# A change to a kernel

A Trainium2 kernel in raw Bass. Each change is traced through the code before it is run; then its result is given, and at the end why.

## The inputs

From the reference program:

~~~python
D_MODEL = 1024
BATCH = 1
SEQ = 512
DEPTH = 1
D_PLE = 256
HEAD_DIM = 64
ROPE_DIM = HEAD_DIM // 4
ROPE_THETA = 500000.0
N_HEADS_A = 8
N_HEADS_B = 8
WIDTH_A = N_HEADS_A * HEAD_DIM
WIDTH_B = N_HEADS_B * HEAD_DIM
N_IDX_HEADS = 8
IDX_DIM = 64
TOPK_MAX = 256
Q_BLOCK = 128
EPS = 1e-6
NEG = -1e30
SPLITS = (WIDTH_A, HEAD_DIM, HEAD_DIM, WIDTH_A,
          N_IDX_HEADS * IDX_DIM, IDX_DIM, N_IDX_HEADS,
          WIDTH_B, WIDTH_B, WIDTH_B, N_HEADS_B, WIDTH_B)
D_IN = sum(SPLITS)
DEPTH_2 = 2
GRID_W = 64
CTX_LEN = 256
D_MIX = D_MODEL
BRANCH_W = D_MIX // 2
A_HEADS = 8
A_QK = BRANCH_W // (2 * A_HEADS)
A_V = 2 * A_QK
CONV_W = 3
C_HEADS = 8
C_HEAD_DIM = BRANCH_W // C_HEADS
NA_KH = 8
NA_KW = 16
D_GROUPS = 8
D_GROUP_W = BRANCH_W // D_GROUPS
ROPE_BASE = 10000.0
N_EVEN = (DEPTH_2 + 1) // 2
N_ODD = DEPTH_2 // 2
EVEN_IN = 8 * BRANCH_W
ODD_IN = 6 * BRANCH_W
_drawn_inputs = setup_inputs
def setup_inputs(seed=0):
    out = dict(first_inputs(seed))
    for name, value in second_inputs(seed + 1).items():
        if name != "x":
            out[name + "_2"] = value
    return out
def setup_inputs(seed=0):
    import zlib
    import numpy as np
    out = dict(_drawn_inputs(seed))
    spreads = {}
    factors = {'g_post': 13.034,
     'g_ple': 17.108,
     'lam_a_2': 64.0,
     'subln_a_2': 34.301,
     'rpb_c_2': 38.17,
     'b_mod_2': 7.485,
     'norm_pre_2': 2.787,
     'norm_post_2': 3.896}
    for name, (base, spread) in spreads.items():
        noise = np.random.default_rng([zlib.crc32(name.encode()), seed]).standard_normal(out[name].shape)
        drawn = base * np.exp(spread * noise) if base else spread * noise
        out[name] = __import__('jax').numpy.asarray(drawn.astype(out[name].dtype))
    for name, factor in factors.items():
        out[name] = (out[name] * factor).astype(out[name].dtype)
    return out
~~~

## The kernel

This version passes the check below. Parts that the changes do not touch are left out, as marked.

~~~python
from contextlib import ExitStack
import numpy as np
import concourse.bass as bass
from concourse import mybir
F32 = mybir.dt.float32
F32R = mybir.dt.float32r
ALU = mybir.AluOpType
ACT = mybir.ActivationFunctionType
AX = mybir.AxisListType
P = 128
S = 512
L = 256
D = 1024
NK = D // P
ST = S // P
LT = L // P
# ... lines 17 to 24 left out
ROOM = 4
# ... lines 26 to 40 left out
WINDOW = 256
# ... lines 42 to 46 left out
UNITS = {}
_n = 0
for _name, _k in STREAM:
    UNITS[_name] = list(range(_n, _n + _k))
    _n += _k
N_UNITS = _n
GRANULES = []
# ... lines 54 to 182 left out
        self.tiles, self.keys, self.maps, self.wide = tiles, keys, maps, wide
# ... lines 184 to 192 left out
def build(nc, dram, out):
    with ExitStack() as ctx:
        def sb(name, shape, dt=F32):
# ... lines 196 to 199 left out
        XH, XL = (sb(n, [P, NK, S], F32R) for n in ("x_high", "x_low"))
        CH, CL = (sb(n, [P, NK, L], F32R) for n in ("ctx_high", "ctx_low"))
# ... lines 202 to 204 left out
        BH, BL = (sb(n, [P, 4, S], F32R) for n in ("b_high", "b_low"))
# ... lines 206 to 212 left out
        TAB = sb("tables_sb", [P, 2, S])
# ... lines 214 to 220 left out
        MA = sb("merge_a", [P, NK, S])
# ... lines 222 to 226 left out
        AR = sb("arena", [P, AR_COLS])
        W_AR = nc.alloc_sbuf_tensor_at("w_spare", [P, 2, 512], dtype=F32R, offset=nc.sbuf_base - 4 * AR_COLS + 4 * 3072)
        CHA, CLA = (t[:, :, :].rearrange("p (a two) n -> p a (two n)", two=2) for t in (CH, CL))
# ... lines 230 to 248 left out
        def sig(name):
            if name not in named:
                named[name] = sem(name)
            return named[name]
        def tile_in(t):
            return sig(f"x_in{t}" if t < ST else f"ctx_in{t - ST}")
        before, begun, tile_norm = {}, {}, {}
# ... lines 256 to 289 left out
        fed, ended = {"i": [], "ab": [], "n": [], "e": []}, {}
# ... lines 291 to 295 left out
        def consumed(eng, key):
            b, n = fills[key]
            eng.wait_ge(bank_free[b], n + 1)
# ... lines 299 to 312 left out
        ATT = {
# ... lines 314 to 322 left out
        def prep_of(name, pr):
            return PREPS[name] + pr
        def query_place(p):
            return QM[:, p % 4, 0, :], QM[:, p % 4, 1, :]
# ... lines 327 to 331 left out
        INDEX = [(pr, t, hh) for pr in range(HEADS // 2) for t in range(1, ST) for hh in range(2)]
# ... lines 333 to 335 left out
        EVEN = [(x, pr, t, hh) for pr in range(HEADS // 2) for x, n in ((False, LT), (True, ST))
# ... lines 337 to 356 left out
        A_QI = arena(7712, 4, S)
        A_SCW = arena(7712, 3, S)
        A_SC = arena(9760, 3, S)
# ... lines 360 to 367 left out
        ROPE_A = ([("keys", A_KF[:, 0, :], K_SWAPPED)]
                  + [(c, q[:, j, :], A_SWAPPED[:, j, :]) for c, q in (("qi", A_QI), ("qa", A_QA)) for j in range(4)])
# ... lines 370 to 382 left out
        G_CX = arena(9216, LT, D)
        G_X3N = [MA[:, 0:2, :].rearrange("p a n -> p (a n)"), arena(5120, D), TAB.rearrange("p a n -> p (a n)"),
                 MA[:, 2:4, :].rearrange("p a n -> p (a n)")]
        rows_of = lambda tiles: [tiles[:, t, :] for t in range(tiles.shape[1])]
        G_T = arena(8192, 4, S)
        E_Q = arena(0, 4, S + L)
        E_V = arena(3072, LT + ST, 512)
# ... lines 390 to 419 left out
        E_O = arena(6144, ST + LT, D)
# ... lines 421 to 423 left out
        N_V = arena(2048, ST + LT, 512)
        N_B = arena(5120, 9, WINDOW)
# ... lines 426 to 441 left out
        PAIR_BIAS = lambda h: N_B[:, 4 * (h % 2):4 * (h % 2) + 4, :].rearrange("p t n -> p (t n)")
# ... lines 443 to 445 left out
        def _(pe):
# ... lines 447 to 454 left out
            def open_two(key, b):
                open_bank(key, b)
                if count[b + 1]:
                    pe.wait_ge(bank_free[b + 1], count[b + 1])
                tied[b + 1] = (bank_free[b], count[b])
# ... lines 460 to 466 stand in the diff
                return open_bank(key, pool[0][n % len(pool[0])])
            def fills_bank(mm, key):
                mm.then_inc(bank_full[fills[key][0]], 1)
            used, tied, unit_read = [0], {}, set()
            by_k = lambda hi, lo, n: [(hi[:, k, :], lo[:, k, :]) for k in range(n)]
            X, C, B, CA = (by_k(*p) for p in ((XH, XL, NK), (CH, CL, NK), (BH, BL, 4), (CHA, CLA, 4)))
            split = lambda name: lambda k: pe.wait_ge(sig(name), k + 1)
            turned = lambda name: lambda k: consumed(pe, (name, k))
            due = []
            def tiles(chunk, k, x, c=None, part="xc"):
                units, spec = UNITS[chunk], SPEC[chunk]
                u = units[k]
                pe.wait_ge(w_hi, u + 1)
                pe.wait_ge(w_lo, u + 1)
                wh, wl = PLACE[u]
                mine = [i for i, s in enumerate(spec) if s[0][-1] in part or ("x" in part and s[0][-1] != "c")]
                gives_back = part == "xc" or u in unit_read
                unit_read.add(u)
                for i in mine:
                    kind, j, a, b = spec[i]
                    n_tiles = 2 if chunk in NARROW else len(spec)
                    key, kk = (chunk, i % n_tiles), k * len(spec) // n_tiles + i // n_tiles
                    first, last = kk == 0, kk == len(units) * len(spec) // n_tiles - 1
                    acc = next_bank(key) if first else BANK[fills[key][0]]
                    hi, lo = (c if kind.endswith("c") else x)[kk]
                    if kind == "fc":
                        one, two = slice(a, a + P), slice(a + P, b)
                        for n, (w, r) in enumerate(((wh, hi), (wh, lo), (wl, hi))):
                            pe.matmul(acc[:, 0:L], w[:, one], r, start=(first and n == 0), stop=False)
                        passes = ((wh[:, two], hi), (wh[:, two], lo), (wl[:, two], hi))
                        o = acc[:, L:2 * L]
                    elif kind == "f":
                        passes = ((wh[:, a:b], hi), (wh[:, a:b], lo), (wl[:, a:b], hi))
                        o = acc[0:b - a, :]
                    else:
                        rows = slice(P * j, P * j + P)
                        passes = ((hi[:, rows], wh[:, a:b]), (hi[:, rows], wl[:, a:b]),
                                  (lo[:, rows], wh[:, a:b]))
                        o = acc[:, 0:b - a]
                    for n, (l, r) in enumerate(passes):
                        mm = pe.matmul(o, l, r, start=(first and n == 0 and kind != "fc"),
                                       stop=(last and n == len(passes) - 1))
                    if last:
                        fills_bank(mm, key)
                        bk, n = fills[key]
                        if i == mine[-1] and gives_back:
                            unit_done[u] = (bank_full[bk], n + 1)
                    elif i == mine[-1] and gives_back:
                        used[0] += 1
                        mm.then_inc(w_used, 1)
                        unit_done[u] = (w_used, used[0])
                    yield
            def slim(chunk):
                units = UNITS[chunk]
                for part, x in enumerate((X, C)):
                    key = (chunk, part)
                    acc = open_bank(key, 6 + part)
                    for k in range(NK):
# ... lines 525 to 531 left out
                        for n, (l, r) in enumerate(((wh, hi), (wh, lo), (wl, hi))):
                            mm = pe.matmul(o, l, r, start=k == 0 and n == 0, stop=k == NK - 1 and n == 2)
                        if k == NK - 1:
# ... lines 535 to 543 left out
            def unit(chunk, k, x, c=None, part="xc"):
                for _ in tiles(chunk, k, x, c, part):
                    pass
            def stream(*chunks):
                for chunk in chunks:
                    for k in range(len(UNITS[chunk])):
                        yield from tiles(chunk, k, X)
            def feed(phase, pieces, n):
                before = set(unit_done)
                for _ in range(n):
                    next(pieces, None)
                new = set(unit_done) - before
                fed[phase].append(max(new) if new else (fed[phase] or [-1])[-1])
                for chunk, units in UNITS.items():
                    if units[-1] in new:
                        ended[chunk] = (phase, len(fed[phase]) - 1)
                while closed:
                    closed_at[closed.pop(0)] = (phase, len(fed[phase]) - 1)
            def modulate(layer, i, half):
                g = GRANULE["m", (layer, i), half]
                pe.wait_ge(raw_in[g % 2], 16 * (g // 2 + 1))
                key = (f"mod{layer}_{i}", 0)
# ... lines 566 to 595 left out
            def gemm(chunk, x, c=None, ready=None, midway=None, part="xc"):
                n = len(UNITS[chunk])
                for k in range(n):
                    if ready:
                        ready(k)
                    unit(chunk, k, x, c, part)
                    if chunk in GUEST and k in (1, 5):
                        modulate(*GUEST[chunk], int(k > 1))
                    if k == min(3, n - 2):
                        turn_due()
                    if k == 5 and midway:
                        midway()
                if chunk in GUEST and GUEST[chunk][1] < 4:
                    due.append(GUEST[chunk])
# ... lines 610 to 637 left out
            def turns(name, tiles, src, ks):
                for k in ks:
                    acc = next_bank((name, k))
                    for t in range(tiles):
                        mm = pe.transpose(acc[:, P * t:P * t + P], src[t][:, P * k:P * k + P], ident)
                    fills_bank(mm, (name, k))
            def turn_pairs(name, src, pairs=range(NK // 2)):
                for p in pairs:
                    acc = next_bank((name, p))
                    for k in range(2):
                        for t in range(LT):
# ... lines 649 to 651 left out
            def score_pair(keys, banks, prep, t, kh, kl, more=()):
                pe.wait_ge(sig("qm"), prep + 1)
                qh, ql = (q[:, P * t:P * t + P] for q in query_place(prep))
                accs = [open_bank(key, bank)[:, 0:kh.shape[-1]] for key, bank in zip(keys, banks)]
# ... lines 656 to 665 left out
            accs = [next_bank(("xT", k)) for k in range(NK)]
            for t in range(ST):
                pe.wait_ge(sig("xn"), t + 1)
                for k in range(NK):
# ... lines 670 to 672 left out
            gemm("keys", X, ready=turned("xT"))
            gemm("qi", X)
            unit("qa", 0, X)
            unit("qa", 1, X)
# ... lines 677 to 684 left out
            for k in range(2, NK):
                unit("qa", k, X)
            pe.wait_ge(sig("ki_split"), 2)
            pool[0] = UPPER
            pieces, n_pieces = stream("qb", "kb"), 2 * 4 * NK
            for first in range(0, len(INDEX), 4):
                for i in (first, first + 2):
                    pr, t, _ = INDEX[i]
                    w = P * (t + 1)
                    b = (i + 2) % 4
                    score_pair([("i", i), ("i", i + 1)], (b, b + 1), prep_of("i", pr), t,
# ... lines 696 to 700 left out
            gemm("ga", X)
            pool[0] = (5, 6, 7, 4, 2, 3)
            gemm("gb", X)
            pool[0] = (0, 1, 2, 3, 5, 6)
            gemm("vb", X)
            def score_both(s):
# ... lines 707 to 719 left out
                accs = score_pair(keys, (s % 3, (s + 1) % 3), prep_of(name, pr), t, kh, kl, more=name == "b")
# ... lines 721 to 727 left out
            def turn_both(s):
# ... lines 729 to 732 left out
                for kt in range(ATT[name].tile(i) + 1):
                    mm = pe.transpose(acc[:, P * kt:P * kt + P], A_P[:, i % 4, P * kt:P * kt + P], ident)
                fills_bank(mm, key)
            def values_both(n):
                name, d = BOTH_DUOS[n]
# ... lines 738 to 743 stand in the diff
                    for hh in range(2):
                        head = 2 * pr + hh
                        v = A_VW[:, kt, 0:64] if name == "a" else A_VB[:, kt, 64 * head:64 * head + 64]
# ... lines 747 to 754 stand in the diff
                if s >= 8 and s % 2 == 0:
                    values_both((s - 8) // 2)
                if s < len(BOTH) and s % 2 == 0:
# ... lines 758 to 763 left out
            gemm("mb0", X)
            gemm("mb1", X)
            gemm("ba0", B, ready=split("oa_lo"))
            gemm("ba1", B)
            gemm("bb0", CA, ready=split("ob_lo"))
# ... lines 769 to 773 left out
            gemm("bb1", CA, ready=turn_input)
            gemm("wo0", X, ready=split("mrg_lo"))
            by_tiles("wo1", X)
            gemm("ple0", B, ready=turned("pT"))
            gemm("ple1", B)
            def behind(name, src, turning, summing, done):
                def ready(k):
                    if k in (1, 2):
                        pool[0] = turning
                        turns(name, ST, src, range(2 * k + 2, 2 * k + 4))
                        pool[0] = summing
                    done(k)
                return ready
# ... lines 787 to 790 left out
            gemm("pg0", X, ready=behind("x1T", rows_of(M_X), (4, 5), pool[0], turned("x1T")))
            pe.wait_ge(sig("cn"), LT)
# ... lines 793 to 800 left out
            by_tiles("pg1", X, last_pair)
            def gate_rows(layer, parts=(4, 5)):
                for i in parts:
                    consumed(pe, (f"mod{layer}_{i}", 0))
# ... lines 805 to 809 left out
            pe.wait_ge(sig("cT_lo"), NK // 2)
            pool[0] = (5, 7)
            for k in range(NK):
                unit("e_q", k, X, C, "c")
            pool[0] = (4, 6)
            for k in range(4):
                unit("e_k", k, X, C, "c")
# ... lines 817 to 820 left out
            for k in range(4, NK):
                unit("e_k", k, X, C, "c")
            pool[0] = (5, 7, 1, 2)
            gemm("e_q", X, C, ready=behind("x2T", G_XN, (3, 0), pool[0], split("x2T_lo")), part="x")
            pool[0] = (3, 0, 4, 6)
            gemm("e_k", X, C, part="x")
            for k in range(NK):
                pool[0] = (5, 7, 1, 2, 4, 6)
                unit("e_v", k, X, C)
# ... lines 830 to 843 left out
            def turn_even(s, c):
# ... lines 845 to 847 left out
                for kt in range(c, min(keys_of(s) // P, c + 4)):
                    mm = pe.transpose(acc[:, P * (kt - c):P * (kt - c) + P], map_place(s, 0)[:, P * kt:P * kt + P], ident)
                fills_bank(mm, key)
            def values_even(d):
# ... lines 852 to 855 left out
                if d == 0:
                    for i in range(ST + LT):
# ... lines 858 to 860 left out
                for kt in range(n):
                    for hh in range(2):
                        head = 2 * pr + hh
                        mm = pe.matmul(acc[64 * hh:64 * hh + 64, 0:P], E_V[:, kt, 64 * head:64 * head + 64],
                                       E_PT[:, 2 * (d % 2) + hh, P * kt:P * kt + P], start=kt == 0, stop=kt == n - 1)
# ... lines 866 to 883 left out
            unit("gc", 0, X, C)
            turn_even(n - 3, 4)
            unit("gc", 1, X, C)
            turn_even(n - 2, 0)
            values_even(n // 2 - 2)
            unit("gc", 2, X, C)
            turn_even(n - 2, 4)
            unit("gc", 3, X, C)
            turn_even(n - 1, 0)
            unit("gc", 4, X, C)
            turn_even(n - 1, 4)
            for k in range(5, NK):
                unit("gc", k, X, C)
                if k == 5:
                    values_even(n // 2 - 1)
                if k >= 5:
                    for i in range(2 * (k - 5), 2 * (k - 5) + 2):
                        pe.wait_ge(sig("sq"), i + 1)
# ... lines 902 to 911 stand in the diff
                    gate_rows(0, (5,))
# ... lines 913 to 951 stand in the diff
                keys = [("n", "S", 2 * d + hh) for hh in range(2)]
                accs = [open_bank(key, 2 * (d % 2) + hh) for hh, key in enumerate(keys)]
                qh, ql = (q[:, P * t:P * t + P] for q in query_place(prep_of("n", pr)))
# ... lines 955 to 964 left out
                qm_last[prep_of("n", pr)] = keys[-1]
# ... lines 966 to 973 left out
                    mm = pe.transpose(acc[:, P * n:P * n + P], p[:, P * n:P * n + P], ident)
                fills_bank(mm, key)
            def values_near(d):
# ... lines 977 to 982 stand in the diff
                acc = open_bank(key, 5)
                for n, v in enumerate(near_values(t)):
                    for hh in range(2):
# ... lines 986 to 1002 left out
            gemm("ud", X)
            gate_rows(1)
            gemm("dft", B, ready=turned("ud"))
# ... lines 1006 to 1011 left out
            mixed = [(KH[:, k, 0:S], KL[:, k, 0:S]) for k in range(4)] + X[4:]
            gemm("oo0", mixed, ready=split("nix_lo"))
            for t in range(ST):
                rows = slice(P * t, P * t + P)
                acc = next_bank(("oo1", t))
                for k, u in enumerate(UNITS["oo1"]):
# ... lines 1018 to 1021 left out
                    for n, (l, w) in enumerate(((hi, wh), (hi, wl), (lo, wh))):
                        mm = pe.matmul(acc[:, :], l[:, rows], w, start=k == 0 and n == 0, stop=k == NK - 1 and n == 2)
# ... lines 1024 to 1027 left out
        def _(pool):
            def low_weights(first, last):
                for u in range(first, last + 1):
# ... lines 1031 to 1034 left out
                    pool.tensor_tensor(PLACE[u][1], RAW[:, g % 2, u % 4, :],
                                       PLACE[u][0].bitcast(F32), ALU.subtract).then_inc(w_lo, 1)
            def low_query(name, pr):
                p = prep_of(name, pr)
                high, out = query_place(p)
                pool.wait_ge(sig("qm_hi"), p + 1)
                pool.wait_ge(sig("qm"), p)
                pool.tensor_tensor(out, QUERIES[name][:, pr, :], high.bitcast(F32), ALU.subtract).then_inc(sig("qm"), 1)
            at = UNITS["gb"][-1] + ROOM
            low_weights(0, at - 1)
            low_query("a", 0)
            low_weights(at, UNITS["vb"][-1] + ROOM - 1)
            at = UNITS["vb"][-1] + ROOM
            for s in range(len(BOTH)):
# ... lines 1049 to 1051 left out
                if s:
                    low_weights(at, fed["ab"][s - 1] + ROOM)
                    at = max(at, fed["ab"][s - 1] + ROOM + 1)
# ... lines 1055 to 1063 left out
            last = UNITS["n_v"][-1] + ROOM - 1
            low_weights(at, UNITS["n_v"][1])
            low_query("n", 0)
            low_weights(UNITS["n_v"][2], last)
            at = last + 1
            for s in range(ATT["n"].steps):
                if s % 8 == 2 and s // 8 < 3:
                    low_query("n", s // 8 + 1)
                if s:
                    low_weights(at, fed["n"][s - 1] + ROOM)
                    at = max(at, fed["n"][s - 1] + ROOM + 1)
# ... lines 1075 to 1077 left out
        def _(sp):
# ... lines 1079 to 1137 left out
            for g in range(N_GRANULES):
# ... lines 1139 to 1166 left out
                elif g >= 2:
                    _, mod, half = GRANULES[g - 2]
# ... lines 1169 to 1181 left out
        def _(act):
            at = [0]
            def high(upto):
                while at[0] <= min(upto, N_UNITS - 1):
                    u = at[0]
                    g = granule_of(u)
                    if u % 4 == 0:
                        act.wait_ge(raw_in[g % 2], 16 * (g // 2 + 1))
                    if before_in_place[u] is not None:
                        act.wait_ge(*unit_done[before_in_place[u]])
                    act.copy(PLACE[u][0], RAW[:, g % 2, u % 4, :]).then_inc(w_hi, 1)
                    at[0] += 1
            def ahead(chunk):
                high(UNITS[chunk][-1] + ROOM - 1)
            def link(ins):
                n = act_step[0] = act_step[0] + 1
                ins.then_inc(sig("act_step"), 1)
                act.wait_ge(sig("act_step"), n)
            act_step = [0]
            def rms(name, n, src, ready, junk, c=SSQ, each=False):
                squares_summed, b = stage("squares_summed", name, n)
                for t in range(n):
                    ready(t)
# ... lines 1205 to 1224 left out
            def guest_rows(mod):
                layer, i = mod
                key = (f"mod{layer}_{i}", 0)
# ... lines 1228 to 1242 left out
            def prep(name, pr, q):
                p = prep_of(name, pr)
                if place_before(name, p) is not None:
                    filled(act, qm_last[place_before(name, p)])
                act.copy(query_place(p)[0], q).then_inc(sig("qm_hi"), 1)
# ... lines 1248 to 1256 left out
            for k in range(NK):
                if k < ROOM:
# ... lines 1259 to 1274 left out
            link(act.activation(W1, Z, ACT.Abs))
# ... lines 1276 to 1281 left out
            for hh in range(2):
                act.copy(CT[64 * hh:64 * hh + HEADS, :], A_F[0:HEADS, 1, :]).then_inc(sig("ct_hi"), 1)
            def prep_i(pr):
# ... lines 1285 to 1293 stand in the diff
                if c == "qi":
                    high(UNITS["qa"][5])
                    act.wait_ge(sig("rope_a_out"), 1)
# ... lines 1297 to 1302 left out
            def prep_b(pr):
                consumed(act, ("qb", pr))
                prep("b", pr, A_QB[:, pr, :])
            for n, i in enumerate(INDEX_SUMS):
                pr, t, hh = INDEX[i]
# ... lines 1308 to 1315 stand in the diff
                frees(act.activation(A_R[:, n % 2, 0:w], ps[:, 0:w], ACT.Relu), ("i", i))
                if ended["qb"] == ("i", n - 1):
                    for j in range(4):
                        ps = filled(act, ("qb", j))
                        frees(act.activation(A_QB[:, j, :], ps[:, :], ACT.Copy, scale=0.125), ("qb", j))
# ... lines 1321 to 1331 left out
            ahead("vb")
            for t in range(ST):
                ps = filled(act, ("vb", t))
                frees(act.copy(A_VB[:, t, :], ps[:, :]), ("vb", t))
            guest_rows(GUEST["vb"])
# ... lines 1337 to 1377 left out
            for s in range(len(BOTH) + 8):
# ... lines 1379 to 1387 left out
                if 1 <= s <= len(BOTH):
                    high(fed["ab"][s - 1] + ROOM)
# ... lines 1390 to 1394 left out
            next_unit = UNITS["mb0"][0] + ROOM
# ... lines 1396 to 1403 left out
            for j in range(NK):
# ... lines 1405 to 1462 left out
            rms("cx", LT, lambda t: G_CX[:, t, :], lambda t: act.wait_ge(sig(f"ctx_in{t}"), 16), M_JUNK, c=8)
# ... lines 1464 to 1548 left out
            def values_even(d):
                x, pr, t, _ = EVEN[2 * d]
# ... lines 1551 to 1580 left out
            high(fed["e"][2 * n - 1] + ROOM)
            turned_even(n - 3, 4)
            high(gate_units[0] + ROOM)
            turned_even(n - 2, 0)
            values_even(n // 2 - 2)
            high(gate_units[1] + ROOM)
            turned_even(n - 2, 4)
            high(gate_units[2] + ROOM)
            turned_even(n - 1, 0)
            high(gate_units[3] + ROOM)
# ... lines 1591 to 1595 left out
            high(gate_units[3] + ROOM)
            for n, i in enumerate(SIX):
                ps = filled(act, ("ms", i))
                frees(act.activation(E_RS[:, i, :], ps[:, :], ACT.Ln, bias=col("eps"), scale=1.0 / 64), ("ms", i))
                if n % 2:
                    high(gate_units[4 + n // 2] + ROOM)
# ... lines 1602 to 1607 left out
            def high_mixed(gated, his, tiles):
                for n, i in enumerate(SIX):
                    act.wait_ge(sig(gated), n + 1)
                    act.copy(his[i], tiles[i]).then_inc(sig("mix_hi"), 1)
                    if gated == "gc_g" and n % 3 == 2:
                        high(UNITS["e_ga"][1 + n // 3] + ROOM)
# ... lines 1614 to 1618 left out
            high(UNITS["e_ga"][0] + ROOM)
            high_mixed("gc_g", [BH[:, j, :] for j in range(4)] + [KH[:, 2 * p:2 * p + 2, 0:L] for p in range(2)], six_of(E_Y))
            ahead("e_ga")
            high(UNITS["eo0"][3])
            gates("e_ga", "e_ga_g", "gc_g")
            high_mixed("e_ga_g", [XH[:, j, :] for j in range(4)] + [CH[:, 2 * p:2 * p + 2, :] for p in range(2)], six_of(E_Q))
            high(UNITS["eo0"][0] + ROOM)
# ... lines 1626 to 1630 left out
            def mixed_out(c, tiles):
                for t in tiles:
# ... lines 1633 to 1639 left out
            def x3_ready(t):
# ... lines 1641 to 1643 left out
                if n < ST + LT:
# ... lines 1645 to 1655 left out
            high(UNITS["n_q"][3])
            mixed_out(0, range(ST, ST + LT))
            high(UNITS["n_q"][-1])
            act.wait_ge(sig("x3_out"), 16 * ST)
            affine_split("x3T", lambda: mixed_out(1, range(ST, ST + LT)))
            def context_out(t):
                e_ready(ST + t)
# ... lines 1663 to 1669 stand in the diff
            ahead("n_q")
            for i in range(4):
                ps = filled(act, ("n_q", i))
                frees(act.activation(N_QT[:, i, :], ps[:, :], ACT.Copy, scale=0.125), ("n_q", i))
            ahead("n_k")
            for i in range(6):
                ps = filled(act, ("n_k", i))
# ... lines 1677 to 1679 left out
            guest_rows(GUEST["n_k"])
            def prep_n(pr):
                consumed(act, ("n_q", pr))
                prep("n", pr, N_QT[:, pr, :])
            prep_n(0)
            ahead("n_v")
            for t in range(ST):
                ps = filled(act, ("n_v", t))
                frees(act.copy(N_V[:, t, :], ps[:, :]), ("n_v", t))
# ... lines 1689 to 1697 left out
            def between(n):
                t, lower = divmod(n, 2)
                of, to = (slice(0, 64), slice(64, P)) if lower else (slice(64, P), slice(0, 64))
                consumed(act, ("n_v", t + lower))
# ... lines 1702 to 1722 left out
            for s in range(steps + 6):
# ... lines 1724 to 1726 left out
                if s:
                    high(fed["n"][s - 1] + ROOM)
# ... lines 1729 to 1759 left out
                ps = filled(act, ("fmix", j))
                act.copy(N_ODD[:, j, 0:HALF - 1], ps[:, HALF + 1:S]).then_inc(sig("odd_out"), 1)
            high(UNITS["oo0"][3])
# ... lines 1763 to 1768 stand in the diff
            act.dma_start(N_QT[:, 0:2, :].rearrange("p a n -> p (a n)"), columns_of(dram["x3"], 3)).then_inc(sig("x_in3"), 16)
            high(UNITS["oo1"][-1])
            for t in range(ST):
                ps = filled(act, ("oo0", t))
                act.activation(M_JUNK[:, 0:512], ps[:, :], ACT.Square, accum_out=scr(SSQ + t)).then_inc(sig("out_squared"), 1)
                act.wait_ge(sig("out_squared"), t + 1)
            link(act.activation(scr(SSQ, ST), scr(SSQ, ST), ACT.Identity, bias=col("eps"), scale=1.0 / D))
            act.activation(scr(95), scr(95), ACT.Sqrt)
            for t in range(ST):
                ps = filled(act, ("oo1", t))
                act.activation(M_JUNK[:, 0:512], ps[:, :], ACT.Square, accum_out=scr(8 + t)).then_inc(sig("out_squared"), 1)
                act.wait_ge(sig("out_squared"), ST + t + 1)
# ... lines 1781 to 1785 left out
        def _(dve):
            dve_step = [0]
            def link(ins):
                dve_step[0] += 1
                ins.then_inc(sig("dve_step"), 1)
                dve.wait_ge(sig("dve_step"), dve_step[0])
            def root_of(name, n, t, c=SSQ):
                root_made, b = stage("root_made", name, n)
                dve.wait_ge(root_made, b + t + 1)
                link(dve.reciprocal(scr(c + t), scr(c + t)))
            def rms(name, n, c=SSQ):
                root_made, b = stage("root_made", name, 1)
                dve.wait_ge(root_made, b + 1)
                link(dve.reciprocal(scr(c, n), scr(c, n)))
# ... lines 1800 to 1804 left out
            def tile_root(name, t, c):
                dve.wait_ge(sig("tile_root"), tile_norm[name, t])
                link(dve.reciprocal(scr(c + t), scr(c + t)))
# ... lines 1808 to 1820 left out
            def low(out, x, hi, hi_name, n):
                dve.wait_ge(sig(hi_name), n)
                return dve.tensor_tensor(out, x, hi.bitcast(F32), ALU.subtract)
# ... lines 1824 to 1832 left out
            for k in range(NK):
                ps = filled(dve, ("xT", k))
                dve.wait_ge(sig("xT_hi"), k + 1)
                frees(dve.scalar_tensor_tensor(XL[:, k, :], ps[:, :], col("g_pre", k), XH[:, k, :].bitcast(F32),
                                               ALU.mult, ALU.subtract), ("xT", k))
            link(dve.memset(MX[:, :, :], 0.0))
# ... lines 1839 to 1844 left out
            link(dve.tensor_tensor(lam4[:, :, 0, :], lam4[:, :, 0, :], lam4[:, :, 1, :], ALU.mult))
            dve.tensor_reduce(scr(80, 2), lam4[:, :, 0, :], AX.X, ALU.add).then_inc(sig("lam_dot"), 1)
# ... lines 1847 to 1850 left out
            link(dve.memset(W2, 1.0))
            dve.wait_ge(sig("lam_exp"), 1)
            link(dve.tensor_tensor(scr(82), scr(81), scr(80), ALU.subtract))
            link(dve.tensor_scalar(scr(82), scr(82), -LAM_INIT, None, ALU.add))
            link(dve.tensor_scalar(scr(83), col("subln"), 1.0 - LAM_INIT, None, ALU.mult))
# ... lines 1856 to 1859 left out
            link(dve.scalar_tensor_tensor(Z, Z, 0.0, W1, ALU.min, ALU.subtract))
            dve.tensor_tensor_scan(W1, W2, Z, 0.0, ALU.mult, ALU.subtract).then_inc(sig("f_sum"), 1)
            dve.wait_ge(sig("ct_clear"), 1)
            dve.wait_ge(sig("ct_hi"), 1)
            for hh in range(2):
                dve.tensor_tensor(CT[64 * hh + 32:64 * hh + 32 + HEADS, :], W1, CT[0:HEADS, :].bitcast(F32), ALU.subtract)\
# ... lines 1866 to 1879 left out
            def rope_a(i):
# ... lines 1881 to 1883 left out
                yield
                dve.tensor_tensor(swapped, swapped, TAB[:, 1, :], ALU.mult).then_inc(sig("rope_a_part"), 1)
                yield
# ... lines 1887 to 1895 stand in the diff
                    frees(dve.tensor_scalar(A_WI, ps[:, :, 8:16], IDX_SCALE, None, ALU.mult), ("vw", 0))
                    consumed(dve, ("vw", 0))
                if i == 1:
                    for n, (k, own) in enumerate(KEY_HALVES):
# ... lines 1900 to 1912 stand in the diff
                if n % 6 == 0 and pr + 1 < HEADS // 2:
                    prep_i(pr + 1)
                consumed(dve, ("i", i))
# ... lines 1916 to 1918 left out
                else:
                    dve.wait_ge(sig("idx_sum"), summed[t] + 1)
                    ins = dve.scalar_tensor_tensor(acc, r, A_WI[:, t, h:h + 1], acc, ALU.mult, ALU.add)
# ... lines 1922 to 1940 left out
            def scale_up(layer):
                a, b = COL[f"npre{layer}"]
                link(dve.scalar_tensor_tensor(MC[:, layer, 8:16, :], MC[:, layer, 8:16, :], 1.0,
# ... lines 1944 to 1966 left out
            link(dve.tensor_scalar(A_MASK[:, 0:P], square("causal"), -1.0, None, ALU.mult))
            tiles = [(t, P * (t + 1), A_SC[:, t - 1, 0:P * (t + 1)], A_SCW[:, t - 1, 0:P * (t + 1)],
                      scr(TOP8 + 8 * (t - 1), 8)) for t in range(1, ST)]
            for t, w, sc, work, best in tiles:
                turn_of(t, dve.tensor_tensor(sc[:, P * t:w], sc[:, P * t:w], square("causal"), ALU.add))
            for n in range(TOPK // 8):
                for t, w, sc, work, best in tiles:
                    tile_ready(t)
                    turn_of(t, dve.max(best, work if n else sc))
                for t, w, sc, work, best in tiles:
# ... lines 1977 to 1982 left out
            for t, w, sc, work, best in tiles:
                tile_ready(t)
                link(dve.tensor_scalar(A_MASK[:, mask_at(t):mask_at(t) + w], work, TAKEN / 2, -NEG, ALU.is_gt, ALU.mult))
# ... lines 1986 to 2005 left out
            def max_b(i, t, m):
                ps = filled(dve, ("b", "S", i, 0))
                dve.tensor_reduce(scr(NEGMAX + i % 4), ps[:, 0:P * (t + 1)], AX.X, ALU.max, negate=True)\
# ... lines 2009 to 2170 left out
            def convolve(j, z, y, w):
                tap = lambda n: col("conv", 4 * n + j)
                link(dve.tensor_scalar(y, z, tap(1), None, ALU.mult))
                link(dve.scalar_tensor_tensor(y[:, 1:w], z[:, 0:w - 1], tap(0), y[:, 1:w], ALU.mult, ALU.add))
                dve.scalar_tensor_tensor(y[:, 0:w - 1], z[:, 1:w], tap(2), y[:, 0:w - 1], ALU.mult, ALU.add)\
                   .then_inc(sig("conv_in_read"), 1)
            def fed_even(s):
                for key, (_, f) in closed_at.items():
# ... lines 2179 to 2205 left out
            for i in SIX:
                pairs, own = ((i,), range(LT, LT + ST)) if i < 4 else ((2 * i - 8, 2 * i - 7), range(LT))
                for pr in pairs:
                    for t in own:
                        consumed(dve, ("e", "O", (LT + ST) * pr + t))
                dve.tensor_tensor(squares_of[i], values[i], values[i], ALU.mult).then_inc(sig("sq"), 1)
            def gates(chunk, name, tiles):
                for n, i in enumerate(SIX):
                    dve.wait_ge(sig(f"{name}_sig"), n + 1)
                    ps = filled(dve, (chunk, i))
                    frees(dve.tensor_tensor(tiles[i], tiles[i], ps[:, :] if i < 4 else pair(ps), ALU.mult), (chunk, i))
                for n, i in enumerate(SIX):
                    consumed(dve, (chunk, i))
                    gt = E_G[:, n, :]
                    dve.tensor_tensor(tiles[i], tiles[i], gt if i < 4 else pair(gt), ALU.mult).then_inc(sig(name), 1)
            def low_mixed(lows, his, tiles, before):
                for n, i in enumerate(SIX):
                    low(lows[i], tiles[i], his[i], "mix_hi", before + n + 1).then_inc(sig("mix_lo"), 1)
# ... lines 2224 to 2235 left out
            gates("e_ga", "e_ga_g", values)
# ... lines 2237 to 2240 left out
            link(dve.tensor_tensor(MC[:, 1, :, :], MC[:, 1, :, :], shifts, ALU.add))
            scale_up(1)
            dve.wait_ge(sig("row0"), 4)
            def x3_normed(t):
                tile_root("x3", t, 0)
                dve.tensor_scalar(G_X3N[t], E_O[:, t, :], scr(t), None, ALU.mult).then_inc(sig("x3n"), 1)
# ... lines 2247 to 2254 left out
            def add_all(name, first, n):
                x3_normed = normed_out(name, n, lambda t: E_O[:, first + t, :], "c3n" if first else "x3n",
                                       lambda t: E_O[:, first + t, :] if first else G_X3N[t], c=first)
# ... lines 2258 to 2265 left out
            affine_split("x3T", 1)
            weigh("eo_c", LT, lambda t: E_O[:, ST + t, :], lambda t: E_ROW[:, 1, :])
            rms("eo_c", LT, c=ST)
            add_all("x3_c", ST, LT)
            affine_pairs("c3T", 1)
            for i in range(6):
                ps = filled(dve, ("n_k", i))
                p = slice(2 * (i - 4), 2 * (i - 4) + 2)
                part = (slice(None), i, slice(0, S)) if i < 4 else (slice(None), p, slice(S, S + L))
                frees(low(KL[part], ps if i < 4 else pair(ps), KH[part], "nk_hi", i + 1), ("n_k", i))
            dve.memset(N_B[:, 8, :], 0.0)
            for t in range(LT):
                ps = filled(dve, ("n_v", ST + t))
                frees(dve.tensor_copy(N_V[:, ST + t, :], ps[:, :]), ("n_v", ST + t))
            def max_n(i, t):
                hh, pr = i % 2, i // (2 * ST)
                key, p = ("n", "S", i), N_P[i % 4]
# ... lines 2283 to 2287 left out
                bias = N_B[:, block:9:8 - block, :]
# ... lines 2289 to 2292 left out
            def norm_n(i, t):
                dve.wait_ge(sig("n_exp"), i + 1)
                link(dve.reciprocal(scr(RINV + i % 4), scr(ROWSUM + i % 4)))
# ... lines 2296 to 2316 left out
            for j in range(4):
                dve.wait_ge(sig("gn_sig"), j + 1)
                link(dve.tensor_tensor(N_G[:, j, :], N_G[:, j, :], MA[:, j, :], ALU.mult))
# ... lines 2320 to 2330 left out
            for j in range(4):
# ... lines 2332 to 2336 left out
                frees(dve.tensor_tensor(whole[:, HALF + 1:S], even[:, HALF - 1:0:-1], odd[:, HALF - 2::-1], ALU.subtract),
# ... lines 2338 to 2347 left out
            for t in range(ST):
                ps = filled(dve, ("oo0", t))
                dve.wait_ge(sig("out_squared"), t + 1)
                link(dve.tensor_tensor(N_O[:, t, 0:512], ps[:, :], N_ROW[:, 0:512], ALU.mult))
# ... lines 2352 to 2358 stand in the diff
                link(dve.reciprocal(scr(8 + t), scr(8 + t)))
                for part in (slice(0, 512), slice(512, D)):
                    dve.scalar_tensor_tensor(N_O[:, t, part], N_O[:, t, part], scr(8 + t), x[:, part], ALU.mult, ALU.add)\
# ... lines 2362 to 2375 left out
~~~

## The check

Each version is built for the chip and then run in the instruction-level simulator with its race detector on. The run must end, and the outputs must be finite and agree with the reference within bounds. A version can fail by a data race, a semaphore race, a deadlock, NaN or inf, wrong values, a read of memory that it has not written, or a refusal by the build. The simulator fills memory that was never written with NaN and refuses most reads of bytes that still belong to an earlier tile.

## Change 1, to the kernel above

~~~diff
--- before.py
+++ after.py
@@ -460,7 +460,7 @@
                 return PS[:, 512 * b:512 * b + 1024]
             ALL, LOWER, UPPER, LAST = tuple(range(8)), tuple(range(4)), tuple(range(4, 8)), (6, 7)
             APART_E = (0, 1, 2, 3, 6, 7)
-            GATED, MEANS = (0, 1, 6, 2, 3, 7), (4, 5)
+            MEANS, GATED = (3, 7), (4, 5, 0, 1, 6, 2)
             pool = [ALL]
             def next_bank(key):
                 n = turn[pool[0]] = turn.get(pool[0], -1) + 1
@@ -738,6 +738,9 @@
                 pr, t = ATT[name].duos[d]
                 for hh in range(2):
                     consumed(pe, (name, "T", 2 * d + hh, 0))
+                if (name, d) == ("b", 0):
+                    for kt in range(ST):
+                        consumed(pe, ("vb", kt))
                 key = (name, "O", d)
                 acc = open_bank(key, 5)
                 for kt in range(t + 1):
@@ -747,8 +750,6 @@
                         mm = pe.matmul(acc[64 * hh:64 * hh + 64, 0:P], v,
                                        A_PT[:, 2 * (d % 2) + hh, P * kt:P * kt + P], start=kt == 0, stop=kt == t)
                 fills_bank(mm, key)
-            for t in range(ST):
-                consumed(pe, ("vb", t))
             pool[0] = LAST
             pieces = stream(*NARROW)
             for s in range(len(BOTH) + 7):
@@ -902,10 +903,13 @@
                         key = ("ms", SIX[i])
                         acc = open_bank(key, 4 + i % 2)
                         fills_bank(pe.matmul(acc[:, :], square("ones_blk"), E_SQ[:, SIX[i], :], start=True, stop=True), key)
+            pool[0] = GATED
+            for _ in zip(tiles("e_ga", 0, X, C), tiles("e_ga", 1, X, C)):
+                pass
             pool[0] = MEANS
             gate_rows(0, (4,))
             pool[0] = GATED
-            for k in range(NK):
+            for k in range(2, NK):
                 unit("e_ga", k, X, C)
                 if k == 4:
                     pool[0] = MEANS
@@ -913,39 +917,37 @@
                     pool[0] = GATED
             mixed = [(BH[:, k, :], BL[:, k, :]) for k in range(4)] + X[:4]
             mixed_c = [(KH[:, k, 0:L], KL[:, k, 0:L]) for k in range(4)] + C[:4]
-            pool[0] = (4, 5, 0, 1, 3)
+            pool[0] = (3, 7, 4, 5, 6)
             gemm("eo0", mixed, mixed_c, ready=lambda k: pe.wait_ge(sig("mix_lo"), 3 * (k // 2) + 3), part="x")
-            pool[0] = (6, 2, 7, 3, 0)
+            pool[0] = (0, 1, 2, 6, 4)
             by_tiles("eo1", mixed, gives_back=False)
-            pool[0] = (4, 5)
+            pool[0] = (3, 7)
             for k in range(NK):
                 unit("eo0", k, mixed, mixed_c, "c")
-            pool[0] = (1, 0)
+            pool[0] = (5, 4)
             for k in range(4):
                 unit("eo1", k, mixed, mixed_c, "c")
             pe.wait_ge(sig("x3n"), ST)
-            pool[0] = (6, 2, 7, 3)
+            pool[0] = (0, 1, 2, 6)
             turns("x3T", ST, G_X3N, range(4))
-            pool[0] = (1, 0)
+            pool[0] = (5, 4)
             for k in range(4, NK):
                 unit("eo1", k, mixed, mixed_c, "c")
             def turn_context():
                 pe.wait_ge(sig("c3n"), LT)
-                pool[0] = (1, 0, 7, 3)
+                pool[0] = (5, 4, 2, 6)
                 turn_pairs("c3T", E_O[:, ST:, :])
-                pool[0] = (4, 5, 6, 2)
-            pool[0] = (4, 5, 6, 2)
-            gemm("n_q", X, ready=behind("x3T", G_X3N, (7, 3), pool[0], split("x3T_lo")), midway=turn_context)
+                pool[0] = (3, 7, 0, 1)
+            pool[0] = (3, 7, 0, 1)
+            gemm("n_q", X, ready=behind("x3T", G_X3N, (2, 6), pool[0], split("x3T_lo")), midway=turn_context)
             pe.wait_ge(sig("c3T_lo"), NK // 2)
-            pool[0] = (1, 0, 7, 3, 4, 5, 6)
+            pool[0] = (5, 4, 2, 6, 3, 7, 0)
             gemm("n_k", X, C)
-            pool[0] = (2, 1, 0, 7, 3, 4)
+            pool[0] = (1, 5, 4, 2, 6, 3)
             gemm("n_v", X, C)
             pool[0] = ALL
             for i in range(6):
                 consumed(pe, ("n_k", i))
-            for i in range(ST + LT):
-                consumed(pe, ("n_v", i))
             def score_near(d):
                 pr, t = ATT["n"].duos[d]
                 pe.wait_ge(sig("qm"), prep_of("n", pr) + 1)
@@ -977,6 +979,9 @@
                 pr, t = ATT["n"].duos[d]
                 for hh in range(2):
                     consumed(pe, ("n", "T", 2 * d + hh))
+                if d == 0:
+                    for i in range(ST + LT):
+                        consumed(pe, ("n_v", i))
                 if d == 1:
                     pe.wait_ge(sig("v_between"), 6)
                 key = ("n", "O", d)
@@ -1285,9 +1290,10 @@
                 act.wait_ge(sig("rope_a_out"), 2 + pr)
                 prep("i", pr, A_QI[:, pr, :])
             for c, q, scale in (("qi", A_QI, 1.0), ("qa", A_QA, -0.125)):
+                if c == "qa":
+                    high(UNITS["qb"][0])
+                    prep_i(0)
                 ahead(c)
-                if c == "qa":
-                    prep_i(0)
                 for j in range(4):
                     ps = filled(act, (c, j))
                     frees(act.activation(q[:, j, :], ps[:, :], ACT.Copy, scale=scale), (c, j))
@@ -1308,8 +1314,8 @@
                 w = P * (t + 1)
                 if n % 6 == 0 and pr + 1 < HEADS // 2:
                     prep_i(pr + 1)
-                if n:
-                    high(fed["i"][n - 1] + ROOM)
+                if n >= 3:
+                    high(fed["i"][n - 3] + ROOM)
                 ps = filled(act, ("i", i))
                 if n >= 2:
                     act.wait_ge(sig("idx_sum"), n - 1)
@@ -1663,7 +1669,9 @@
             def context_summed(t):
                 act.wait_ge(sig("x3"), ST + t + 1)
             rms("eo_c", LT, lambda t: E_O[:, ST + t, :], context_out, M_JUNK, c=ST)
+            high(UNITS["n_k"][1])
             rms("x3_c", LT, lambda t: E_O[:, ST + t, :], context_summed, M_JUNK, c=ST, each=True)
+            high(UNITS["n_k"][3])
             affine_pairs("c3T")
             for h in range(2):
                 act.dma_start(PAIR_BIAS(h), dram["bias"][h]).then_inc(sig(f"bias_in{h}"), 16)
@@ -1763,6 +1771,8 @@
             for j in range(4):
                 act.wait_ge(sig("fmix_g"), j + 1)
                 act.copy(XH[:, 4 + j, :], N_Y[:, j, :]).then_inc(sig("nix_hi"), 1)
+                if j:
+                    high(UNITS["oo0"][3 + j])
             act.wait_ge(sig("nix_lo"), 8)
             for t in range(3):
                 act.dma_start(N_X[:, t, :], columns_of(dram["x3"], t)).then_inc(sig(f"x_in{t}"), 16)
@@ -1887,9 +1897,16 @@
                 dve.wait_ge(sig("rope_a_part"), 2 * i + 2)
                 dve.tensor_tensor(q, q, swapped, ALU.add).then_inc(sig("rope_a_out"), 1)
                 yield
+            def prep_i(pr):
+                p = prep_of("i", pr)
+                high, out = query_place(p)
+                dve.wait_ge(sig("qm_hi"), p + 1)
+                dve.tensor_tensor(out, A_QI[:, pr, :], high.bitcast(F32), ALU.subtract).then_inc(sig("qm"), 1)
             for i in range(5):
                 for _ in rope_a(i):
                     pass
+                if i == 3:
+                    prep_i(0)
                 if i == 0:
                     ps = filled(dve, ("vw", 0)).rearrange("p (t n) -> p t n", t=ST)
                     link(dve.tensor_copy(A_VW[:, :, 0:64], ps[:, :, 16:80]))
@@ -1900,13 +1917,7 @@
                         for m, rows in enumerate((own, half_of(1) if own == half_of(0) else half_of(0))):
                             low(BL[rows, k, :], A_KF[own, 0, :], BH[own, k, :], "ki_hi", 2 * n + m + 1)\
                                 .then_inc(sig("ki_split"), 1)
-            def prep_i(pr):
-                p = prep_of("i", pr)
-                high, out = query_place(p)
-                dve.wait_ge(sig("qm_hi"), p + 1)
-                dve.tensor_tensor(out, A_QI[:, pr, :], high.bitcast(F32), ALU.subtract).then_inc(sig("qm"), 1)
             summed, query_ropes = {}, (part for i in range(5, 9) for part in rope_a(i))
-            prep_i(0)
             for n, i in enumerate(INDEX_SUMS):
                 pr, t, hh = INDEX[i]
                 h, w = 2 * pr + hh, P * (t + 1)
@@ -2352,7 +2363,6 @@
             for t in range(ST):
                 x = N_X[:, t, :] if t < 3 else N_QT[:, 0:2, :].rearrange("p a n -> p (a n)")
                 ps = filled(dve, ("oo1", t))
-                dve.wait_ge(sig("out_squared"), ST + t + 1)
                 link(dve.tensor_tensor(N_O[:, t, 512:], ps[:, :], N_ROW[:, 512:], ALU.mult))
                 dve.wait_ge(sig(f"x_in{t}"), 64)
                 dve.wait_ge(sig("out_root"), t + 1)
~~~

### Trace

1. The diff in order.
   - PE pools: `MEANS` becomes (3, 7) and `GATED` becomes (4, 5, 0, 1, 6, 2).
   - PE: the `("vb", kt)` waits move into `values_both` at `("b", 0)`.
   - PE: `e_ga` units 0 and 1 run zipped, ahead of `gate_rows(0, (4,))`. The bank tuples from `eo0` to `n_v` are renumbered.
   - PE: the `n_v` waits move into `values_near` at `d == 0`.
   - ACT: `high(UNITS["qb"][0])` and `prep_i(0)` come before `ahead("qa")`.
   - ACT: the index loop loads from `fed["i"][n - 3]`, for `n >= 3`.
   - ACT: `high(UNITS["n_k"][1])`, `high(UNITS["n_k"][3])` and `high(UNITS["oo0"][3 + j])` are added.
   - DVE: `prep_i(0)` moves to `i == 3` of the rope loop.
   - DVE: the `oo1` loop loses `dve.wait_ge(sig("out_squared"), ST + t + 1)`.

2. Bank renumbering. The map from old to new `GATED` is 0→4, 1→5, 6→0, 2→1, 3→6, 7→2; `MEANS` gives 4→3, 5→7. Applied to the old (4,5,0,1,3), it gives (3,7,4,5,6). Applied to (6,2,7,3,0), it gives (0,1,2,6,4). (1,0,7,3,4,5,6) gives (5,4,2,6,3,7,0) and (2,1,0,7,3,4) gives (1,5,4,2,6,3). Every later tuple is the same permutation.

3. Zipped `e_ga`. Can unit 1 accumulate before unit 0 opened the bank? `zip` advances unit 0 tile i, then unit 1 tile i. For unit 0 `kk` is 0, so `next_bank` is called; unit 1 has `kk` 1 and uses `BANK[fills[key][0]]`. Both yield six times, and the end of the first generator leaves no instruction of the second unissued. Each bank gets `start=True` once.
   Banks 4 and 5 last held the `ms` results 4 and 5. ACT frees them with the `Ln` activations at n = 4 and 5 (in some order of `SIX`), before any weight load that needs `e_ga` progress. `high(UNITS["e_ga"][0] + ROOM)` comes later. No cycle shows in the printed lines.

4. Moved `vb` and `n_v` waits. Who reads `A_VB` before them? Only `values_both`, for name "b", and the wait stands before its first matmul at d = 0. `N_V` is read in `values_near`; its d = 0 waits cover all six tiles. The scores and transposes read neither. ACT and DVE issue those copies before their attention loops, so the later waits hold nothing up. The order of `BOTH_DUOS` is left out.

5. `prep_i(0)`. DVE now waits for `qm_hi` at i = 3. ACT gives it after `rope_a_out >= 2`, which keys (i = 0) and `qi` 0 (i = 1) have already reached. ACT also passes `high(UNITS["qb"][0])`, which can wait only on earlier units and on raw loads; with `ki_split` raised at i == 1, the `qa` units do not depend on DVE's i = 3 work in the printed lines.
   DVE's read of `A_QI[:, 0, :]` follows its own rope write. Is that ordered? `qm_hi` comes from an ACT copy that itself waited on `rope_a_out`, so the write is complete. The name is defined before the loop. This closes.

6. Index lag. There are 64 pieces over 24 steps, four pieces per unit, so about two thirds of a unit per step. Assuming an even spread (the feed line is left out), at n = 1 about unit 1 is needed and `ahead("qa")` gives `qb` 2. At n = 5 unit 3 is needed at most; `fed[2]` has two done units, giving 1 + 4 = 5. At n = 21 unit 14 is needed; `fed[18]` gives 11 + 4 = 15. After the loop unit 15 is needed and `fed[20]` gives 17. No starvation.

7. `n_k` loads. Before `rms("x3_c")`, `n_k[1]` would need `n_q[1]` done, taking four ring places. PE calls `turn_context` only after `n_q[5]`, so it does not yet wait for `c3n`. `high(UNITS["n_k"][3])` then needs `n_q[3]`, still before `turn_context`. `c3n` needs the second `rms`, which ACT has already issued. The four `c3T` pairs have four banks (5, 4, 2, 6), so PE reaches `n_q[7]` without `affine_pairs`. The slot table is left out; nothing printed makes a cycle.

8. `oo0` loads. At j = 1, `oo0[4]` needs at most `oo0[0]`, which waits for `nix_lo >= 1`. At j = 3, `oo0[6]` needs `oo0[2]` and `nix_lo >= 3`. The first four operands are `KH`, and the j-th `XH` copy is issued before the load. No later `nix_hi` is needed, so this closes.

9. The `oo1` wait. PE fills a bank for `("oo1", t)`. ACT does `ps = filled(act, ("oo1", t))`, then `act.activation(M_JUNK[:, 0:512], ps[:, :], ACT.Square, ...).then_inc(sig("out_squared"), 1)`. DVE does `ps = filled(dve, ("oo1", t))`, then at once `tensor_tensor(N_O[:, t, 512:], ps[:, :], N_ROW[:, 512:], ALU.mult)`.
   For t = 0 the old DVE wait was 5: four `oo0` squares and the first `oo1` square. Now DVE has seen at most `out_squared >= 4` from the `oo0` loop, which says nothing of the fifth. Both engines are released by the same bank-full count.

10. Does another wait order the two reads? `x_in{t}` and `out_root` come after the DVE read, so for t = 0 they are too late. ACT's `act.wait_ge(sig("out_squared"), ST + t + 1)` orders ACT only with itself. Nothing printed makes ACT wait for DVE's read of `oo1`. For t = 1 the preceding `out_root >= 1` may cover something, but t = 0 is bare.

11. Are two reads harmless? By value they are: neither changes PSUM, and `out_root` still guards the statistic. By bank they are not: the Trainium skill on PSUM says that ScalarE and VectorE touching one bank and quadrant at once raises a collision, reads against reads included, and that the readers mostly get wrong data. The bank is not arbitrated. Both reads cover all 128 partitions and the same 512 columns. The `oo0` loop keeps its `out_squared` wait, though its multiply takes no value from the square, so that wait separates the bank reads. The removed one did the same.

12. Weighing. The renumbering, moved waits and earlier loads close as far as they are printed. The remaining fault is the unordered ACT and DVE access to the first `oo1` bank, both ready at the same bank-full event. A value-only race check would ignore two reads, which leaves some chance of a pass; a bank-conflict check should report it. The forecast is a PSUM bank conflict near the end of the kernel.

Verdict before the run: it fails with a data race (chance of passing: 36 in 100).

### Result

The version failed with a data race.

~~~text
RaceCondition: Single-core race (core 0)
READ(arena) without proper synchronization with prior op WRITE(arena) which is DVE instruction #1003, but this READ is only synchronized with DVE instructions through #1002.
Prior Instruction I-15117 : DVE Memset out=[dt.float32@arena_set+7168:[[13072, 128], [1, 256]]] mode=Const constant=0 
Current Instruction I-15124 : DVE TENSOR_TENSOR_REDUCE_ADD_MAX wait:S[bias_in0]>=16 out=[dt.float32@arena_set+7424:[[13072, 128], [1, 512]], dt.float32@small_set+16:[[96, 128], [1, 1]]] in=[dt.float32@psum_set:[[4096, 128], [1, 512]], dt.float32@arena_set+5120:[[13072, 128], [2048, 2], [1, 256]], -3000000000000000300000000000000, 1] isa_opcode=175 verify=True op_name=TENSOR_TENSOR_REDUCE_ADD_MAX rd1_en=True subdim=0 shape=CustomDveShape.STT imm2=0.0 row=2 perf_max=0 stateful=False 
~~~

## Trying a fix

The message names two DVE instructions. I-15117 is `dve.memset(N_B[:, 8, :], 0.0)`: 5120 + 8 * 256 = 7168, 256 columns. I-15124 is the fused subtraction and maximum of `max_n`, whose `bias` reads blocks at 5120 and 7168. It is ordered only through #1002, likely the last `n_k` subtraction; the memset is #1003. Formerly PE waited for all `n_v` tiles before the first score, and DVE's own `n_v` copies follow the memset, so the score's bank-full count covered it. Moving those waits into `values_near` removed that cover. The memset needs its own completion wait, which `link` gives without returning PE's waits. The same slip, an ordering lost with a wait, stands in the `oo1` loop: steps 9 to 11 show ACT and DVE reading one bank unordered, a trn2 collision though not this message. That wait returns.

~~~diff
--- before.py
+++ after.py
@@ -2285,5 +2285,5 @@
                 part = (slice(None), i, slice(0, S)) if i < 4 else (slice(None), p, slice(S, S + L))
                 frees(low(KL[part], ps if i < 4 else pair(ps), KH[part], "nk_hi", i + 1), ("n_k", i))
-            dve.memset(N_B[:, 8, :], 0.0)
+            link(dve.memset(N_B[:, 8, :], 0.0))
             for t in range(LT):
                 ps = filled(dve, ("n_v", ST + t))
@@ -2364,4 +2364,5 @@
                 x = N_X[:, t, :] if t < 3 else N_QT[:, 0:2, :].rearrange("p a n -> p (a n)")
                 ps = filled(dve, ("oo1", t))
+                dve.wait_ge(sig("out_squared"), ST + t + 1)
                 link(dve.tensor_tensor(N_O[:, t, 512:], ps[:, :], N_ROW[:, 512:], ALU.mult))
                 dve.wait_ge(sig(f"x_in{t}"), 64)
~~~

`link` adds one to `dve_step` and waits for exactly that count, so the zero block is written before any later DVE instruction starts. The wait depends only on the memset and cannot close a cycle. The `out_squared` wait is the one of the passing kernel, and its counts are unchanged. The remaining risk is another access, in the near attention or after it, that leaned on the moved `n_v` waits in lines left out. A pass is likely. Chance of passing: 84 in 100.

The patched version passed the check.

The run confirms that the first score's read was the reported race and that linking the memset removes it; the patched version was not run on a chip. The patch cures the race for the check and keeps the `n_v` waits moved. The restored `out_squared` wait takes back that part of the change; no run tested it alone, so its need is not proven. "fused subtraction and maximum" is false: the message says `TENSOR_TENSOR_REDUCE_ADD_MAX`, an addition and a maximum.

## Why change 1 failed

The rule is in the message: a read must be synchronised with the write, even on one engine. Before the change the cover was indirect: PE's wait on the later `n_v` copies, then DVE's wait for the score.

The Trainium skill calls a same-engine read-after-write unsafe without a semaphore, but its measured cases vanish with one intervening DVE op. The two `n_v` copies stand between here, so a chip probably is not harmed (not run).

On a chip. Only the checker objects to this; by the code and the pages no harm to the result on a chip follows (not run).

The trace in hindsight. The forecast of a data race was right, but by a wrong cause: the trace blamed a bank conflict at `oo1`, while the message names the memset of `N_B` and its reader.

Step 4 decided it wrongly. It asked only who reads `N_V`, not what else the old `n_v` waits ordered. Step 12 is false in "moved waits and earlier loads close" and "The remaining fault".

The arithmetic in steps 2, 6, 8 and 9 recounts correctly. Steps 3, 6 and 7 rested on the left-out spec, feed and slot lines.

The runs do not settle the `oo1` doubt: the first stopped earlier, and the patched version has the wait back. The unordered reads alone were not run.

To carry over. When a wait is moved later, list every access that its increment had covered through the producing engine's earlier instructions, unsignalled memsets included, and check each conflicting access that can now run before the wait and has no other ordering.
